# A change to a kernel

A Trainium2 kernel in raw Bass. Each change is traced through the code before it is run; then its result is given, and at the end why.

## The inputs

From the reference program:

~~~python
D_MODEL = 1024
BATCH = 1
SEQ = 1024
DEPTH = 2
DEC_BATCH = 8
DEC_SEQ = 8
PAST_LEN = 1024
PAGE_SIZE = 128
N_MIXERS = 2
N_A = (DEPTH + 1) // 2
N_B = DEPTH // 2
RW_HEAD = 64
RW_HEADS = D_MODEL // RW_HEAD
RW_DECAY_LORA = 64
RW_AAA_LORA = 64
RW_GATE_LORA = 160
RW_GN_EPS = 64e-5
ATT_GROUPS = ((128, 1), (512, 4), (2048, 16))
N_GROUPS = 3
ATT_HEADS = 8
ATT_HEAD_DIM = 64
ATT_WIDTH = ATT_HEADS * ATT_HEAD_DIM
ATT_SCALE = ATT_HEAD_DIM ** -0.5
ROT_DIM = ATT_HEAD_DIM // 4
ROPE_THETA = 500000.0
D_FF = 2816
CONV_W = 3
NORM_EPS = 1e-6
F32 = jnp.float32
kernel_name = 'hybrid_rwkv7_dilated_swa_convffn_step'
_drawn_inputs = setup_inputs
def setup_inputs(seed: int = 0) -> dict:
    key = jax.random.key(seed)
    ks = iter(jax.random.split(key, 64))
    nrm = lambda shape, scale=1.0: jax.random.normal(next(ks), shape, F32) * scale
    D = D_MODEL
    H, N = RW_HEADS, RW_HEAD
    F2 = 2 * D_FF
    wl = [min(w, PAST_LEN) for (w, _) in ATT_GROUPS]
    kvshape = lambda L: (N_B, DEC_BATCH, L, 2, ATT_HEADS, ATT_HEAD_DIM)
    return {
        'x_prompt': nrm((BATCH, SEQ, D)),
        'x_sample': nrm((DEC_BATCH, DEC_SEQ, D)),
        'state_shift': nrm((N_A, DEC_BATCH, D)),
        'state_wkv': nrm((N_A, DEC_BATCH, H, N, N), 0.3),
        'cache_kv_w128': nrm(kvshape(wl[0])),
        'cache_kv_w512': nrm(kvshape(wl[1])),
        'cache_kv_w2048': nrm(kvshape(wl[2])),
        'state_conv': nrm((DEPTH, DEC_BATCH, CONV_W - 1, F2)),
        'norm_g': 1.0 + nrm((DEPTH, 4, D), 0.05),
        'rw_mu': jax.random.uniform(next(ks), (N_A, 6, D), F32),
        'rw_wr': nrm((N_A, D, D), D ** -0.5),
        'rw_wk': nrm((N_A, D, D), D ** -0.5),
        'rw_wv': nrm((N_A, D, D), D ** -0.5),
        'rw_wo': nrm((N_A, D, D), D ** -0.5),
        'rw_w0': nrm((N_A, D), 0.5),
        'rw_w1': nrm((N_A, D, RW_DECAY_LORA), D ** -0.5),
        'rw_w2': nrm((N_A, RW_DECAY_LORA, D), 0.3 * RW_DECAY_LORA ** -0.5),
        'rw_a0': nrm((N_A, D), 0.5),
        'rw_a1': nrm((N_A, D, RW_AAA_LORA), D ** -0.5),
        'rw_a2': nrm((N_A, RW_AAA_LORA, D), 0.3 * RW_AAA_LORA ** -0.5),
        'rw_g1': nrm((N_A, D, RW_GATE_LORA), D ** -0.5),
        'rw_g2': nrm((N_A, RW_GATE_LORA, D), RW_GATE_LORA ** -0.5),
        'rw_kk': 0.85 + nrm((N_A, D), 0.05),
        'rw_ka': 1.0 + nrm((N_A, D), 0.05),
        'rw_rk': nrm((N_A, H, N), 0.1),
        'rw_lnx_g': 1.0 + nrm((N_A, D), 0.05),
        'rw_lnx_b': nrm((N_A, D), 0.02),
        'at_wqkv': nrm((N_B, D, 3 * N_GROUPS * ATT_WIDTH), D ** -0.5),
        'at_wo': nrm((N_B, ATT_WIDTH, D), ATT_WIDTH ** -0.5),
        'ff_wup': nrm((DEPTH, D, F2), D ** -0.5),
        'ff_conv_w': nrm((DEPTH, CONV_W, F2), CONV_W ** -0.5),
        'ff_conv_b': nrm((DEPTH, F2), 0.02),
        'ff_wdown': nrm((DEPTH, D_FF, D), D_FF ** -0.5),
    }
def setup_inputs(seed=0):
    import zlib
    import numpy as np
    out = dict(_drawn_inputs(seed))
    spreads = {}
    factors = {}
    for name, (base, spread) in spreads.items():
        noise = np.random.default_rng([zlib.crc32(name.encode()), seed]).standard_normal(out[name].shape)
        drawn = base * np.exp(spread * noise) if base else spread * noise
        out[name] = __import__('jax').numpy.asarray(drawn.astype(out[name].dtype))
    for name, factor in factors.items():
        out[name] = (out[name] * factor).astype(out[name].dtype)
    return out
~~~

## The kernel

This version passes the check below. Parts that the changes do not touch are left out, as marked.

~~~python
from contextlib import ExitStack
import numpy as np
import concourse.bass as bass
from concourse import mybir
F32 = mybir.dt.float32
ACT = mybir.ActivationFunctionType
ALU = mybir.AluOpType
AX = mybir.AxisListType
D, SEQ, NB, NS = 1024, 1024, 8, 8
P = 128
KT = D // P
T = SEQ + NB * NS
DFF = 2816
FT = DFF // P
PAIRS, HD, C = D // 128, 64, 64
NCH = T // C
# ... lines 17 to 19 left out
DEC = float(np.exp(-0.5))
# ... lines 21 to 23 left out
class Machine:
    def __init__(self, nc, ctx):
# ... lines 26 to 43 left out
        self.H = self.h[:, :].rearrange("p (k t) -> p k t", t=T)
# ... lines 45 to 62 left out
def rmsnorm(m, gain, src):
# ... lines 64 to 67 left out
    with ExitStack() as ctx:
# ... lines 69 to 72 left out
        def _(act):
# ... lines 74 to 78 left out
            for b, (t0, n) in enumerate(TB):
                act.activation(rs[:, 0, t0:t0 + n], m.ps[:, b, 0:n], ACT.Sqrt,
                               bias=m.eps[:, 0:1], scale=1.0 / D).then_inc(rooted, 1)
# ... lines 82 to 90 left out
        def _(dve):
# ... lines 92 to 95 left out
            for k in range(KT):
                g = m.ng[:, gain * KT + k:gain * KT + k + 1]
                dve.scalar_tensor_tensor(out=m.H[:, k, :], in0=src[:, k, :], scalar=g, in1=rs[:, 1, :],
                                         op0=ALU.mult, op1=ALU.mult).then_inc(scaled, 1)
def tail(m, a, layer, src, kt, weights, mixed, reload=None):
# ... lines 101 to 111 left out
    with ExitStack() as ctx:
        sem = lambda n: ctx.enter_context(nc.semaphore(f"t{layer}_{n}"))
# ... lines 114 to 190 left out
        def _(pe):
# ... lines 192 to 226 left out
            def expand(f, q, b):
# ... lines 228 to 235 left out
                for k in range(KT):
                    mm = pe.matmul(m.ps[:, 3 * q + b, 0:n], wt[f % 2][q][:, k, :], m.H[:, k, t0:t0 + n],
# ... lines 238 to 282 left out
        def _(act):
            def square(p, n, b, k, x):
# ... lines 285 to 291 left out
                else:
                    before = (KT - 1) * b + k - (3, 2)[n]
                    if before > 0:
                        act.wait_ge(summed[n], NSUM * p + before)
                    dst = SQ[p][n][:, slot(n, b, k), 0:w]
                return act.activation(dst, x, ACT.Square)
            def root(p, n, b):
                act.wait_ge(stat, count(p, n, b))
                act.activation(ROOT[p][n], m.ps[:, 6, 0:3], ACT.Sqrt, bias=m.eps[:, 0:1], scale=1.0 / D).then_inc(rooted, 1)
            def take(p, b, k):
# ... lines 302 to 304 left out
                out = mixed if p == 0 else m.H
                act.activation(out[:, k, t0:t0 + n], m.ps[:, u % 6, 0:n], ACT.Copy)
                square(p, 0, b, k, m.ps[:, u % 6, 0:n]).then_inc(taken, 1)
            def squares(p, b):
# ... lines 309 to 312 left out
            def collect(p):
                for b in range(NBLK):
                    for k in range(KT):
# ... lines 316 to 318 left out
                        if b and k == 2 and norms[p] == 2:
                            squares(p, b - 1)
# ... lines 321 to 324 left out
            for s in range(4):
                act.activation(hp[:, s, 0:2], m.ident[:, 0:2], ACT.Copy, scale=0.0)
            for n, (f, q, b) in enumerate(ups):
                if n == 2:
                    squares(0, 2)
# ... lines 330 to 353 left out
            if norms[1] == 2:
                squares(1, NBLK - 1)
                root(1, 1, NBLK - 1)
        @block.vector
        def _(dve):
            def add_up(p, n, b, k):
# ... lines 360 to 362 left out
                dve.drain()
# ... lines 364 to 381 left out
            def normed(p, b, gain):
                t0, w = TB[b]
                dve.wait_ge(spread, count(p, 1, b))
                for k in range(KT):
                    ins = dve.scalar_tensor_tensor(out=m.H[:, k, t0:t0 + w], in0=m.X[:, k, t0:t0 + w],
# ... lines 387 to 389 left out
            def steps(p, b, k):
                x, gains = ((mixed, (g_mix, g_pre)), (m.H, (g_ffn, g_next)))[p]
# ... lines 392 to 413 left out
            for f in range(FT):
# ... lines 415 to 419 left out
                for q, dst in enumerate((gate, cval)):
# ... lines 421 to 427 left out
                    parts = ((dst[:, 0:SEQ], lambda j: row[:, j:j + SEQ]), (sview(dst), lambda j: pview(row)[:, :, j:j + NS]))
                    for out, tap in parts:
                        dve.tensor_scalar(out, tap(0), cw(0), cw(3), ALU.mult, ALU.add)
                    for j in (1, 2):
                        for out, tap in parts:
                            dve.drain()
# ... lines 434 to 453 left out
def rwkv_inputs(m, a, scratch):
# ... lines 455 to 457 left out
    NU = 3 * PAIRS
    with ExitStack() as ctx:
        sem = lambda n: ctx.enter_context(nc.semaphore(f"in_{n}"))
# ... lines 461 to 471 left out
        prev = tiles(m.tmp, KT * L1 + 48, KT, NB)
        last = tiles(m.tmp, KT * L1 + 112, KT, 1 + NB)
        block = ctx.enter_context(nc.Block())
        @block.sync
        def _(sp):
            sp.dma_start(mu, a["mu"]).then_inc(params, 16)
            sp.dma_start(prev, a["shiftT"]).then_inc(params, 16)
# ... lines 479 to 482 left out
            sp.dma_start(a["o_shift"], last).then_inc(rows_out, 16)
# ... lines 484 to 498 left out
        def _(pool):
            pool.tensor_copy(last, m.H[:, :, SEQ - 1:T:NS]).then_inc(kept, 1)
        @block.vector
        def _(dve):
            dve.wait_ge(params, 48)
            dve.tensor_tensor(xx[:, :, 1:SEQ], m.H[:, :, 0:SEQ - 1], m.H[:, :, 1:SEQ], ALU.subtract)
            dve.tensor_scalar(xx[:, :, 0:1], m.H[:, :, 0:1], -1.0, None, ALU.mult)
            for k in range(KT):
                hs = m.H[:, k, SEQ:T].rearrange("p (b s) -> p b s", b=NB)
                xs = xx[:, k, SEQ:T].rearrange("p (b s) -> p b s", b=NB)
                dve.tensor_tensor(xs[:, :, 1:NS], hs[:, :, 0:NS - 1], hs[:, :, 1:NS], ALU.subtract)
                ins = dve.tensor_tensor(xs[:, :, 0], prev[:, k, :], hs[:, :, 0], ALU.subtract)
            ins.then_inc(shifted, 1)
            dve.wait_ge(shifted, 1)
            for j, (_n, row) in enumerate(MIXES):
                for k in range(KT):
                    if j >= 2:
                        dve.wait_ge(product, (3, 6, 12, 12 + 24, 12 + 48)[j - 2])
                    dve.scalar_tensor_tensor(out=mix[j % 2][:, k, :], in0=xx[:, k, :], scalar=mu[:, row, k:k + 1],
                                             in1=m.H[:, k, :], op0=ALU.mult, op1=ALU.add).then_inc(mixed, 1)
        @block.tensor
        def _(pe):
# ... lines 521 to 536 left out
            for j in range(3):
                with pe.Fori(0, PAIRS // 2) as i:
# ... lines 539 to 557 left out
                for s in range(2):
                    for b, (t0, n) in enumerate(TB):
                        act.wait_ge(product, i * 6 + (12 + 3 * s + b + 1))
                        act.activation(stage[:, s, t0:t0 + n], m.ps[:, 3 * s + b, 0:n], ACT.Copy).then_inc(copied, 1)
def rwkv_core(m, a, scratch):
    nc = m.nc
    PC = NCH - 1
    SC = NCH - 1
    LAST = PAIRS - 1
    PIPE = [(0, "sa", 0), (0, "sa", 1), (0, "sa", 2), (0, "kn"), (0, "bonus")]
    for i in range(PAIRS):
# ... lines 569 to 580 stand in the diff
    order = [(e[0], e[1], half) for e in PIPE for half in (e[2:] or (0, 1))]
    for n, u in enumerate(order):
        PAIR[u], FULL[u] = n % 3, n + 1
        BEFORE[u] = order[n - 3] if n >= 3 else None
        who = "a" if u[1] in BY_ACT else "d"
        counts[who] += 1
        TAKEN[u] = (who, counts[who])
    CHAIN = {}
    for n, st in enumerate(("at", "kq", "rb", "rk", "bt", "kt", "vt", "bv")):
        CHAIN[st, 0], CHAIN[st, 1] = 2 * n + 1, 2 * n + 2
    STEPS = PC
    def numbered(first, events, end):
        order = list(first)
        for i in range(PAIRS):
            order += [(i + d, n) for d, n in events if 0 <= i + d < PAIRS]
# ... lines 596 to 603 stand in the diff
        consts, zeroed, ld_k, ld_v, ld_w, ld_g, ld_s, out_s = (
            sem(n) for n in ("consts", "zeroed", "load_k", "load_v", "load_lora", "load_gate", "load_state", "state_out"))
        full, outd, outa, am = (sem(n) for n in ("psum_full", "dve_out", "act_out", "level_mask"))
        prep_d, gn_d, acts, small_ps = (sem(n) for n in ("prep_dve", "norm_dve", "act_done", "small_psum"))
        sampw, stp, std, sst, masked, done = (sem(n) for n in ("sample_w", "state_psum", "state", "sample_state", "batch_masked", "pair_done"))
        row = lambda reg, n: reg[:, n * T:(n + 1) * T]
        ch = lambda t: t.rearrange("p (c s) -> p c s", s=C)
        Rt, Qt = [row(m.x, n) for n in (0, 1, 6)], [row(m.x, n) for n in (2, 3)]
        BB = [row(m.x, n) for n in (4, 5)]
        V, G, Kk, SG, A, LS, EP, EI, B, K = (row(m.big, n) for n in (0, 1, 2, 3, 4, 5, 6, 7, 8, 9))
        SQ = row(m.big, 11)
        YTS = [m.H[:, PAIRS - 2 + n, :] for n in range(2)]
        ATc, KQc, RBc, RKc, BTc, KTc, VTc, QTc, BVc, AMc, Yc, Tc = (ch(row(r, n)) for r, n in (
            (m.big, 12), (m.big, 13), (m.big, 14), (m.big, 15), (m.big, 19), (m.big, 20), (m.big, 21),
            (m.w, 0), (m.w, 1), (m.w, 2), (m.w, 3), (m.w, 4)))
        Xc, Gc, Hc, Sc = KQc, KQc, Tc, QTc
        Ec, Nc = ch(row(m.big, 10)), ch(row(m.x, 7))
        Bc, Kc, Vc = ch(B), ch(K), ch(V)
# ... lines 622 to 633 left out
        two, bones = small(C), small(P)
# ... lines 635 to 637 left out
        lg = small(2 * P).rearrange("p (n j) -> p n j", n=2)
        pv = small(8 * PAIRS).rearrange("p (i n) -> p i n", i=PAIRS)
# ... lines 640 to 678 left out
        def wait_full(eng, i, st, half):
            eng.wait_ge(full, FULL[i, st, half])
# ... lines 681 to 685 left out
        def _(sp):
            def fetch(dst, n, signal):
                sp.dma_start(dst, scratch[n]).then_inc(signal, 16)
            sp.dma_start(lw, a["lw2"][0, :, 0:2, :]).then_inc(ld_w, 16)
            sp.dma_start(pv, a["pv"].rearrange("i p n -> p i n")).then_inc(consts, 16)
            fetch(Kk, PAIRS, ld_k)
            for t, n in ((reset, "c_reset"), (ms, "c_masks"), (two, "c_two"), (bones, "c_bones"),
                         (mean64, "c_mean64"), (rowb, "c_rowb")):
                sp.dma_start(t, a[n]).then_inc(consts, 16)
            for lo, hi in halves:
                sp.dma_start(lm[lo:hi], a["c_level"][lo:hi, :, lo:hi]).then_inc(consts, 16)
            fetch(Rt[0], 0, ld_r[0])
            fetch(V, 2 * PAIRS, ld_v)
            sp.dma_start(sbc, a["s0c"][0]).then_inc(ld_s, 16)
            wait_full(sp, 0, "sa", 2)
            sp.dma_start(lw, a["lw2"][1, :, 0:2, :]).then_inc(ld_w, 16)
            sp.dma_start(lg, a["lw2"][0, :, 2:4, :]).then_inc(ld_g, 16)
            for i in range(PAIRS):
# ... lines 704 to 725 stand in the diff
            sp.wait_ge(out_s, 16 * PAIRS)
        @block.gpsimd
        def _(pool):
            pool.memset(qm, 0.0).then_inc(zeroed, 1)
            pool.wait_ge(consts, 9 * 16)
            for i in range(PAIRS):
                for half, (c0, c1) in enumerate(((0, 8), (8, NCH))):
                    wait_taken(pool, i, "at", half)
                    pool.tensor_tensor(AMc[:, c0:c1, :], ATc[:, c0:c1, :], bc(lm[:, 0, :], c1 - c0), ALU.mult).then_inc(am, 1)
                pool.wait_ge(acts, ACTS[i, "U"])
# ... lines 736 to 739 left out
        def _(act):
            def gates(i, g):
                t0, n = TB[g]
                wait_full(act, i, "sa", g)
                for q, (dst, bias) in enumerate(((SG, PW0), (A, PA0))):
                    ins = act.activation(dst[:, t0:t0 + n], m.ps[:, 2 * PAIR[i, "sa", g] + q, 0:n], ACT.Sigmoid, bias=col(i, bias))
                ins.then_inc(outa, 1)
            def out_gate(i, half):
                wait_full(act, i, "g", half)
                act.activation(flat(G, half), flat_ps(i, "g", half), ACT.Copy).then_inc(outa, 1)
            def squares(j):
                act.wait_ge(prep_d, prepared(j, "q0"))
                act.activation(EP, Qt[j % 2], ACT.Square).then_inc(acts, 1)
            def roots(j):
                act.wait_ge(small_ps, SUMS[j, "keys"])
                act.activation(rootk, m.ps[:, 6, 0:LANE], ACT.Sqrt).then_inc(acts, 1)
            def powers(j):
                act.wait_ge(prep_d, prepared(j, "diff"))
# ... lines 758 to 765 stand in the diff
                act.activation(pend[j % 2][:, 0:PC], EP[:, C - 1:SEQ:C], ACT.Copy)
                act.activation(pend[j % 2][:, PC:PC + NB], EP[:, SEQ + NS - 1:T:NS], ACT.Copy).then_inc(acts, 1)
            def out(i, st, dst, scale=1.0):
                wait_full(act, i, st, 0)
                act.activation(octet(dst, 0), octet_ps(i, st, 0), ACT.Copy, scale=scale).then_inc(outa, 1)
                wait_full(act, i, st, 1)
                act.activation(octet(dst, 1), octet_ps(i, st, 1), ACT.Copy, scale=scale)
                act.activation(dst[:, SC, :], sample_psum(i, st), ACT.Copy, scale=scale).then_inc(outa, 1)
            def deviations(i):
                wait_taken(act, i, "mean", 1)
                act.activation(SQ, YTS[i % 2], ACT.Square).then_inc(acts, 1)
            def deviation_roots(i):
                act.wait_ge(small_ps, SUMS[i, "vars"])
                act.activation(rootv, m.ps[:, 6, 0:LANE], ACT.Sqrt, bias=m.eps[:, 1:2], scale=1.0 / HD).then_inc(acts, 1)
# ... lines 780 to 782 left out
            squares(0)
            roots(0)
            powers(0)
            inverse_powers(0)
            act.wait_ge(zeroed, 1)
            for i in range(PAIRS):
                ahead = i + 1 if i < LAST else None
                act.wait_ge(prep_d, prepared(i, "ready"))
                if ahead:
                    gates(ahead, 0)
                    gates(ahead, 1)
                out(i, "bt", BTc)
                if ahead:
                    gates(ahead, 2)
                out(i, "kt", KTc)
                out(i, "vt", VTc)
                if ahead:
                    squares(ahead)
# ... lines 801 to 815 stand in the diff
                out(i, "z2", Yc)
# ... lines 817 to 838 stand in the diff
        def _(dve):
            def normal_key(j):
                dve.wait_ge(ld_k, 16 * (j + 1))
                dve.tensor_scalar(Qt[j % 2], Kk, col(j, PKK), None, ALU.mult).then_inc(prep_d, 1)
            def decays(j):
                wait_taken(dve, j, "sa", 2)
                dve.tensor_tensor_scan(LS, reset, SG, 0.0, ALU.mult, ALU.add)
                dve.drain()
                dve.tensor_tensor(SG, LS, SG, ALU.subtract).then_inc(prep_d, 1)
            def keys(j):
                dve.tensor_scalar(EI, A, -1.0, col(j, PKA), ALU.add, ALU.mult)
                dve.drain()
                dve.scalar_tensor_tensor(out=Kk, in0=EI, scalar=1.0, in1=Kk, op0=ALU.add, op1=ALU.mult)
            def bonus_terms(j):
                dve.wait_ge(ld_r[j % 3], 16 * (j // 3 + 1))
                dve.drain()
                dve.scalar_tensor_tensor(out=EI, in0=Rt[j % 3], scalar=col(j, PRK), in1=Kk, op0=ALU.mult,
                                         op1=ALU.mult).then_inc(prep_d, 1)
            def inverse_norms(j):
                dve.wait_ge(acts, ACTS[j, "roots"])
                dve.tensor_scalar(rootk, rootk, 1e-12, None, ALU.max)
                dve.drain()
                dve.reciprocal(rootk, rootk).then_inc(prep_d, 1)
            def unit_keys(j):
                for half in range(2):
                    wait_full(dve, j, "kn", half)
                    dve.tensor_tensor(lanes(Qt[j % 2], half), lanes(Qt[j % 2], half), lanes_ps(j, "kn", half), ALU.mult).then_inc(outd, 1)
            def bonuses(j):
                dve.wait_ge(ld_v, 16 * (j + 1))
                for half in range(2):
                    wait_full(dve, j, "bonus", half)
                    dve.tensor_tensor(flat(BB[j % 2], half), flat(V, half), flat_ps(j, "bonus", half), ALU.mult).then_inc(outd, 1)
            def scale_a(j):
                wait_taken(dve, j, "kn", 1)
                dve.tensor_tensor(A, A, Qt[j % 2], ALU.mult)
            def scale_r(j):
                dve.wait_ge(acts, ACTS[j, "powers"])
                dve.tensor_tensor(Rt[j % 3], Rt[j % 3], EP, ALU.mult)
            def scale_q(j):
                dve.tensor_tensor(Qt[j % 2], Qt[j % 2], SG, ALU.mult)
# ... lines 879 to 887 stand in the diff
                dve.wait_ge(stp, i * (PC - 1) + c)
                dst = Sc[:, c, :] if c < PC - 1 else sout[:, 8, :]
                dve.scalar_tensor_tensor(out=dst, in0=m.ps[:, 7, 0:HD], scalar=pend[i % 2][:, c:c + 1],
                                         in1=Nc[:, c, :], op0=ALU.mult, op1=ALU.add).then_inc(std, 1)
            def steps(i, *sts):
                for st in sts:
                    for half in range(2):
                        if i >= 0 and CHAIN[st, half] < PC:
                            step(i, CHAIN[st, half])
            def mask(i, st, which, dst):
# ... lines 898 to 905 left out
            def add_states(i):
                YT = ch(YTS[i % 2])
                wait_taken(dve, i, "yl", 1)
                for half in range(2):
                    wait_full(dve, i, "ys", half)
                    dve.tensor_tensor(octet(YT, half), octet(YT, half), octet_ps(i, "ys", half), ALU.add).then_inc(outd, 1)
            def center(i):
                YT = YTS[i % 2]
                for half in range(2):
                    wait_full(dve, i, "mean", half)
                    dve.tensor_tensor(flat(YT, half), flat(YT, half), flat_ps(i, "mean", half), ALU.subtract).then_inc(outd, 1)
            def sample_state(i):
# ... lines 918 to 921 left out
                dve.drain()
                dve.tensor_tensor(sout[:, 0:NB, :], sout[:, 0:NB, :],
                                  pend[i % 2][:, PC:PC + NB].unsqueeze(2).broadcast_to([P, NB, HD]), ALU.mult).then_inc(sst, 1)
            def inverse_deviations(i):
                dve.wait_ge(acts, ACTS[i, "deviation_roots"])
                dve.reciprocal(rootv, rootv).then_inc(gn_d, 1)
            def normed(i):
                YT = YTS[i % 2]
                for half in range(2):
                    wait_full(dve, i, "vn", half)
                    dve.scalar_tensor_tensor(out=lanes(YT, half), in0=lanes(YT, half), scalar=col(i, PLG), in1=lanes_ps(i, "vn", half),
                                             op0=ALU.mult, op1=ALU.mult).then_inc(outd, 1)
            def finish(i):
                YT = YTS[i % 2]
                dve.drain()
                dve.scalar_tensor_tensor(out=YT, in0=YT, scalar=col(i, PLB), in1=BB[i % 2], op0=ALU.add, op1=ALU.add)
                wait_taken(dve, i, "g", 1)
                dve.drain()
                dve.tensor_tensor(m.H[:, i, :], YT, G, ALU.mult).then_inc(done, 1)
# ... lines 941 to 954 left out
            def from_one(i, st, dst):
                for half in range(2):
                    wait_full(dve, i, st, half)
                    ins = dve.tensor_tensor(octet(dst, half), bc2(two), octet_ps(i, st, half), ALU.subtract)
                    if half and st == "t0":
                        ins = dve.tensor_tensor(dst[:, SC, :], two, sample_psum(i, st), ALU.subtract)
# ... lines 961 to 977 left out
            for i in range(PAIRS):
                ahead = i + 1 if i < LAST else None
                mask(i, "at", 0, ATc)
# ... lines 981 to 987 left out
                steps(i - 1, "bt", "kt", "vt", "bv")
# ... lines 989 to 992 left out
                from_one(i, "t0", Xc)
                if ahead:
                    keys(ahead)
                for l in range(1, 6):
# ... lines 997 to 1003 left out
                    if l < 5:
                        update(i, f"x{l}", Xc)
# ... lines 1006 to 1010 left out
                update(i, "y5", Yc)
# ... lines 1012 to 1020 left out
                from_one(i, "E", Ec)
                if ahead:
                    scale_b(ahead)
                for half in range(2):
                    wait_full(dve, i, "N", half)
                    ends = pend[i % 2][:, 8 * half:8 * half + 8].rearrange("p (c e) -> p e c", e=2)
                    dve.tensor_tensor(octet(Nc, half), octet_ps(i, "N", half),
                                      ends.unsqueeze(3).broadcast_to([P, 2, 4, HD]), ALU.mult).then_inc(outd, 1)
                for half in range(2):
                    wait_full(dve, i, "RP", half)
                    r = octet(ch(Rt[i % 3]), half)
                    dve.tensor_tensor(r, r, octet_ps(i, "RP", half), ALU.subtract).then_inc(outd, 1)
                wait_taken(dve, i, "N", 1)
# ... lines 1034 to 1036 left out
            sample_state(LAST)
            for c in range(1, PC):
                step(LAST, c)
            add_states(LAST)
            center(LAST)
            inverse_deviations(LAST)
            normed(LAST)
            finish(LAST)
        @block.tensor
        def _(pe):
# ... lines 1047 to 1065 left out
            def out_gate(i, half):
                pe.wait_ge(ld_g, 16 * (i + 1))
                free(i, "g", half)
                for b in ((0, 1), (2,))[half]:
                    t0, n = TB[b]
                    pe.matmul(block_ps(i, "g", b), lg[:, 0, :], lora[:, 1, t0:t0 + n], start=True, stop=False)
                    mm = pe.matmul(block_ps(i, "g", b), lg[0:32, 1, :], lora[0:32, 2, t0:t0 + n], start=False, stop=True)
                mm.then_inc(full, 1)
# ... lines 1074 to 1084 left out
            def key_sums(j):
                pe.wait_ge(acts, ACTS[j, "squares"])
# ... lines 1087 to 1089 left out
            def key_norms(j):
                pe.wait_ge(prep_d, prepared(j, "inv"))
                spread(j, "kn", rootk)
            def bonus(j):
                pe.wait_ge(prep_d, prepared(j, "rkr"))
                project(j, "bonus", bones, EI)
            def means(i):
                wait_taken(pe, i, "ys", 1)
                project(i, "mean", mean64, YTS[i % 2])
            def var_sums(i):
                if i + 2 < PAIRS:
                    pe.wait_ge(acts, ACTS[i + 2, "roots"])
                else:
                    pe.wait_ge(sst, i + 1)
                pe.wait_ge(acts, ACTS[i, "deviations"])
                sums(SQ)
            def var_norms(i):
                pe.wait_ge(gn_d, i + 1)
                spread(i, "vn", rootv)
            def side(h, c, kind):
                return heads[h ^ (c % 2 if kind == "crossed" else 0)]
            def step(i, c):
                pe.wait_ge(std, i * STEPS + c)
# ... lines 1113 to 1120 stand in the diff
                    if before is not None:
                        before(half)
                    for c0 in range(8 * half, min(8 * half + 9, last), 2):
                        for q, (lhs, rhs) in enumerate(parts):
                            for c in range(c0, min(c0 + 2, 8 if half == 0 else last)):
                                for h in range(2):
                                    r, o = side(h, c, source), side(h, c, target)
                                    bank, col0 = place(i, st, c)
                                    mm = pe.matmul(m.ps[o, bank, col0:col0 + C], lhs[r, c, :], rhs[r, c, :] if len(rhs.shape) == 3 else rhs[r],
                                                   start=(q == 0), stop=(q == len(parts) - 1))
                    mm.then_inc(full, 1)
            def y_part(i, c, lhs, rhs, start, stop, source, width=(0, C)):
                bank, col0 = place(i, "yl", c)
                for h in range(2):
                    r, o = side(h, c, source), heads[h]
# ... lines 1136 to 1138 left out
            def y_local(i, Rch):
                for half in range(2):
                    free(i, "yl", half)
                    for c0 in range(8 * half, 8 * half + 8, 2):
                        for q, (lhs, rhs) in enumerate(((Gc, RBc), (VTc, RKc))):
                            for c in (c0, c0 + 1):
                                mm = y_part(i, c, lhs[:, c, :], rhs[:, c, :], c0 % 8 == 0 and q == 0, q == 1, "crossed")
                    if half:
                        pe.wait_ge(acts, ACTS[i, "U"])
                        for b in range(NB):
                            y_part(i, SC, sbc[:, b, :], Rch[:, SC, b * NS:(b + 1) * NS], False, False, "plain", (b * NS, (b + 1) * NS))
                        y_part(i, SC, Us, RBc[:, SC, :], False, False, "plain")
                        mm = y_part(i, SC, VTc[:, SC, :], RKc[:, SC, :], False, True, "plain")
                    mm.then_inc(full, 1)
            def y_states(i):
                pe.wait_ge(std, i * STEPS + PC - 1)
                wait_taken(pe, i, "RP", 1)
                Rch = ch(Rt[i % 3])
                for half in range(2):
                    free(i, "ys", half)
                    for c in range(8 * half, 8 * half + 8):
                        bank, col0 = place(i, "ys", c)
# ... lines 1161 to 1171 left out
            for l in range(6):
                for r in heads:
                    mm = pe.matmul(m.ps[r, 7, l * C:(l + 1) * C], lm[r, l, :], two[r], start=True, stop=True)
# ... lines 1175 to 1181 left out
            bonus(0)
            for i in range(PAIRS):
                ahead = i + 1 if i < LAST else None
                Qch, Rch = ch(Qt[i % 2]), ch(Rt[i % 3])
                pe.wait_ge(prep_d, prepared(i, "ready"))
                chunks(i, "at", [(Bc, Qch)], "plain", "crossed")
                chunks(i, "kq", [(Kc, Qch)], "plain", "crossed")
                chunks(i, "rb", [(Bc, Rch)], "plain", "crossed")
                if ahead:
                    gates(ahead, 0)
                chunks(i, "rk", [(Kc, Rch)], "plain", "crossed")
                if ahead:
                    gates(ahead, 1)
                chunks(i, "bt", [(Bc, two)], "plain", "crossed")
                if ahead:
                    gates(ahead, 2)
                chunks(i, "kt", [(Kc, two)], "plain", "crossed")
                chunks(i, "vt", [(Vc, two)], "plain", "crossed")
                chunks(i, "bv", [(KQc, VTc)], "crossed", "plain",
                       lambda half: (wait_taken(pe, i, "vt", half), wait_taken(pe, i, "kq", half)))
# ... lines 1202 to 1209 stand in the diff
                    def ready_t(half):
                        wait_taken(pe, i, f"x{l - 1}" if l > 1 else "t0", half)
# ... lines 1212 to 1227 stand in the diff
                    var_norms(i - 1)
                chunks(i, "qt", [(Qch, two)], "plain", "plain")
                chunks(i, "y5", [(Tc, Yc)], "plain", "plain", ready_x)
                pe.wait_ge(acts, ACTS[i, "queries"])
                if i:
                    pe.wait_ge(acts, ACTS[i - 1, "deviation_roots"])
                else:
                    pe.wait_ge(acts, ACTS[1, "roots"])
                pe.wait_ge(ld_s, 16 * (i + 1))
                for b in range(NB):
                    for r in heads:
                        mm = pe.matmul(m.ps[r, 6, 0:C], qm[r, b * C:(b + 1) * C], sbc[r, b, :], start=(b == 0), stop=(b == NB - 1))
                mm.then_inc(small_ps, 1)
                if ahead:
                    bonus(ahead)
# ... lines 1243 to 1259 stand in the diff
            means(LAST)
            var_sums(LAST)
            var_norms(LAST)
AO_TILE = 13
def prompt_attention(m, a, scratch):
    nc = m.nc
    SLOTS = [(i, g) for i in range(AP_) for g in range(3)]
    NSLOT = len(SLOTS)
    STEPS = [[("Q", 0)], [("Q", 1)], [("Q", 2), ("rQ", 0)], [("K", 0), ("rQ", 1)], [("K", 1), ("rQ", 2)], [("K", 2), ("rK", 0)],
             [("V", 0), ("rK", 1)], [("V", 1), ("rK", 2)], [("V", 2)], [("T", 0), ("T", 1)]]
# ... lines 1270 to 1276 left out
    with ExitStack() as ctx:
        sem = lambda n: ctx.enter_context(nc.semaphore(f"pa_{n}"))
# ... lines 1279 to 1285 left out
        Q, K, V, R, QP, COS, SIN = [bt(0), bt(4)], [bt(1), bt(5)], bt(2), bt(3), bt(6)[:, 0:SEQ], bt(20), bt(21)
        rows = {"Q": Q, "K": K, "V": [V, V]}
# ... lines 1288 to 1313 left out
        def before(g, n):
# ... lines 1315 to 1324 left out
        def _(sp):
# ... lines 1326 to 1332 left out
            for s, (i, g) in enumerate(SLOTS):
                for t, n in enumerate("QKV"):
# ... lines 1335 to 1337 left out
                    if n == "V":
                        sp.wait_ge(roped, 2 * s + 2)
                        wait_taken(sp, s, ("V", 2))
                        for k, src in enumerate((Q[s % 2], K[s % 2], V)):
                            sp.dma_start(scratch[k, i + g * 4], src[:, SEQ:T]).then_inc(kvst, 16)
                        sp.dma_start(a["o_k"][i + g * 4], K[s % 2]).then_inc(kvst, 16)
                        sp.dma_start(a["o_v"][i + g * 4], V).then_inc(kvst, 16)
            sp.wait_ge(kvst, 16 * 5 * NSLOT)
        @block.tensor
        def _(pe):
            def product(s, p, ks):
# ... lines 1349 to 1355 left out
                for k in ks:
                    mm = pe.matmul(m.ps[:, ring(s, p), 0:w], wt[t][:, k, :], m.H[:, k, t0:t0 + w], start=(k == 0), stop=(k == KT - 1))
# ... lines 1358 to 1365 left out
            def transposes(s, p):
                g = SLOTS[s][1]
                wait_taken(pe, s, ("V", 2))
                wait_taken(pe, *PIECES[NUMBER[s, p] - 2])
                for n in range(4 * p[1], 4 * p[1] + 4):
                    for half, lhs in stationary(V, g, n):
# ... lines 1372 to 1377 left out
            def advance(s, n, part):
                if s >= NSLOT:
                    return
                for p in STEPS[n]:
                    if p[0] in ("Q", "K", "V"):
# ... lines 1383 to 1387 left out
            def scores(s, n):
# ... lines 1389 to 1393 left out
                for q, kt in ((0, before(g, n)), (1, n)):
                    for h in range(2):
# ... lines 1396 to 1399 left out
                        mm = pe.matmul(m.ps[:, 2 + 2 * (n % 2) + h, q * P:(q + 1) * P], lhs, tok(K[s % 2][r], g, kt),
                                       start=True, stop=True)
                mm.then_inc(sfull, 1)
            def turn(s, n):
# ... lines 1404 to 1407 left out
                for h in range(2):
                    for q in range(2):
                        if q or before(g, n) is not None:
# ... lines 1411 to 1413 left out
            def values(s, n):
# ... lines 1415 to 1421 left out
                b4 = before(g, n)
# ... lines 1423 to 1449 left out
        def _(act):
            def take_piece(s, p):
# ... lines 1452 to 1459 left out
                if p == ("V", 0) and s:
# ... lines 1461 to 1463 left out
            def exps(s, n):
                act.wait_ge(maxed, 8 * s + n + 1)
                lo = 0 if before(SLOTS[s][1], n) is not None else P
                for h in range(2):
                    ins = act.activation(SM[n % 2][:, h, lo:2 * P], SM[n % 2][:, h, lo:2 * P], ACT.Exp,
                                         bias=nm[:, n, h:h + 1], accum_out=zz[:, n, h:h + 1])
                ins.then_inc(expd, 1)
            def take_turned(s, n):
# ... lines 1472 to 1475 left out
                lo = 0 if before(SLOTS[s][1], n) is not None else 1
                act.activation(PT[n % 2][:, :, lo:2, :], ps[:, :, lo:2, :], ACT.Copy).then_inc(pt, 1)
            def weight(i, g):
                act.wait_ge(diff, 3 * i + g + 1)
                act.activation(nmz(i, g)[:, 1, 0:SEQ], nmz(i, g)[:, 1, 0:SEQ], ACT.Exp).then_inc(wexp, 1)
            for step in STEPS:
                for p in step:
                    if p[0] in ("Q", "K", "V", "T"):
                        take_piece(0, p)
            for s, (i, g) in enumerate(SLOTS):
                for n in range(10):
# ... lines 1487 to 1492 left out
                    if s + 1 < NSLOT:
                        for p in STEPS[n]:
                            if p[0] in ("Q", "K", "V", "T"):
# ... lines 1496 to 1499 left out
        def _(dve):
            def turned(s, p):
# ... lines 1502 to 1509 left out
                dve.drain()
# ... lines 1511 to 1516 left out
                dve.drain()
            def bias(s, n):
                g = SLOTS[s][1]
                lo, k0 = (0, 0) if before(g, n) is not None else (P, 1)
# ... lines 1521 to 1537 left out
            def merge(i, n):
                N, M, Z = ([nmz(i, g)[:, c, 0:SEQ] for g in range(3)] for c in range(3))
                low = QP
                if n == 0:
                    dve.drain()
                    dve.tensor_tensor(low, M[0], M[1], ALU.min)
                    dve.drain()
                    dve.tensor_tensor(low, low, M[2], ALU.min)
                if n == 1:
                    dve.drain()
                    for g in range(3):
                        dve.tensor_tensor(M[g], low, M[g], ALU.subtract).then_inc(diff, 1)
                if n in (3, 4, 5):
                    dve.wait_ge(wexp, 3 * i + n - 2)
                    dve.tensor_tensor(N[n - 3], N[n - 3], M[n - 3], ALU.mult)
                    dve.tensor_tensor(Z[n - 3], Z[n - 3], M[n - 3], ALU.mult)
                if n in (6, 7):
                    dve.drain()
                    dve.tensor_tensor(Z[0], Z[0], Z[n - 5], ALU.add)
                    dve.tensor_tensor(N[0], N[0], N[n - 5], ALU.add)
                if n == 8:
                    dve.drain()
                    dve.reciprocal(Z[1], Z[0])
                if n == 9:
                    dve.drain()
                    dve.tensor_tensor(AO[:, i, 0:SEQ], N[0], Z[1], ALU.mult)
# ... lines 1564 to 1582 left out
def sampled_attention(m, a, scratch):
# ... lines 1584 to 1586 left out
    with ExitStack() as ctx:
        sem = lambda n: ctx.enter_context(nc.semaphore(f"sa_{n}"))
        qkv_in, base_in, zeroed, vtfull, vtaken, queries, sfull, biased, maxed, expd, inverted, ptfull, pt, ofull, otaken, turned, placed = (
            sem(n) for n in ("qkv_in", "mask_in", "zeroed", "v_psum", "v_tok", "queries", "scores", "biased", "maxed",
# ... lines 1591 to 1647 left out
        def _(pe):
# ... lines 1649 to 1653 left out
            def scores(i):
                for b in range(2):
                    pe.wait_ge(kin[b], 16 * (i + 1))
                if i == 0:
                    pe.wait_ge(queries, 1)
# ... lines 1659 to 1707 left out
        def _(act):
# ... lines 1709 to 1711 left out
            for i in range(ROUNDS):
                act.wait_ge(maxed, i + 1)
                act.activation(ss, ss, ACT.Exp, bias=nm, accum_out=zz).then_inc(expd, 1)
# ... lines 1715 to 1723 left out
                for b in range(2):
# ... lines 1725 to 1727 left out
                    act.activation(outs[:, b, :], m.ps[:, 6 + b, 0:P], ACT.Copy, scale=rz).then_inc(otaken, 1)
        @block.vector
        def _(dve):
# ... lines 1731 to 1738 left out
            ins.then_inc(queries, 1)
            dve.wait_ge(base_in, 64)
            for i in range(ROUNDS):
# ... lines 1742 to 1746 left out
                dve.drain()
# ... lines 1748 to 1765 left out
def hybrid_step(nc, a):
    rkv = nc.dram_tensor("rkv_scratch", [3 * PAIRS, P, T], F32, kind="Internal").ap()
    qkv = nc.dram_tensor("qkv_scratch", [3, 3 * AP_, P, NB * NS], F32, kind="Internal").ap()
    with ExitStack() as ctx:
# ... lines 1770 to 1774 left out
        tail(m, a, 0, m.H, KT, a["wo"], tiles(m.big, 0, KT, T), reload=a["xT"])
        prompt_attention(m, a, qkv)
        sampled_attention(m, a, qkv)
        tail(m, a, 1, tiles(m.big, AO_TILE * T, AP_, T), AP_, a["at_wo"], m.H)
# ... lines 1779 to 1843 left out
def _rwkv_arrays(inp):
# ... lines 1845 to 1852 left out
    lw2 = np.zeros((PAIRS, P, 4, P), np.float32)
    cut = lambda w: w.reshape(w.shape[0], PAIRS, P).transpose(1, 0, 2)
    lw2[:, 0:64, 0] = cut(g("rw_w2"))
    lw2[:, 64:128, 1] = cut(g("rw_a2"))
    lw2[:, :, 2] = cut(g("rw_g2")[0:P])
    lw2[:, 0:32, 3] = cut(g("rw_g2")[P:])
    r["lw2"] = lw2
    pv = np.zeros((PAIRS, P, 8), np.float32)
    for j, n in enumerate(("rw_w0", "rw_a0", "rw_kk", "rw_ka", "rw_rk", "rw_lnx_g", "rw_lnx_b")):
        pv[:, :, j] = g(n).reshape(PAIRS, P)
    r["pv"] = pv
    s0 = g("state_wkv").reshape(NB, PAIRS, 2, HD, HD).transpose(1, 2, 4, 0, 3)
    r["s0c"] = np.ascontiguousarray(s0).reshape(PAIRS, P, NB, HD)
    bd = np.zeros((PAIRS, 2, HD, NB, 2, HD), np.float32)
    for h in range(2):
        bd[:, h, :, :, h] = s0[:, h]
    r["s0bd"] = bd.reshape(PAIRS, P, NB, P)
# ... lines 1870 to 1887 left out
    cw, cb, st = (np.asarray(inp[n]) for n in ("ff_conv_w", "ff_conv_b", "state_conv"))
# ... lines 1889 to 1891 left out
    st = st.reshape(2, NB, 2, 2, FT, P)
# ... lines 1893 to 1895 left out
_OUTS = {"o_y": (P, KT, T), "o_shift": (P, KT, 1 + NB), "o_state": (PAIRS, P, 9, HD),
         "o_k": (3 * AP_, P, T), "o_v": (3 * AP_, P, T), "o_conv": (2, 2 * FT, P, 2 + 2 * NB)}
def kernel(**inputs):
# ... lines 1899 to 1911 left out
    st = o["o_state"].reshape(PAIRS, 2, HD, 9, HD).transpose(3, 0, 1, 4, 2).reshape(9, 2 * PAIRS, HD, HD)
# ... lines 1913 to 1920 left out
~~~

## The check

Each version is built for the chip and then run in the instruction-level simulator with its race detector on. The run must end, and the outputs must be finite and agree with the reference within bounds. A version can fail by a data race, a semaphore race, a deadlock, NaN or inf, wrong values, a read of memory that it has not written, or a refusal by the build. The simulator fills memory that was never written with NaN and refuses most reads of bytes that still belong to an earlier tile.

## Change 1, to the kernel above

~~~diff
--- before.py
+++ after.py
@@ -569,12 +569,14 @@
         prev, ahead = i > 0, i < LAST
         gate = [[(i + 1, "sa", g)] if ahead else [] for g in range(3)]
         PIPE += [(i, "at"), (i, "kq"), (i, "rb")] + gate[0] + [(i, "rk")] + gate[1] + [(i, "bt")] + gate[2] + [(i, "kt"), (i, "vt"), (i, "bv")]
-        PIPE += ([(i - 1, "ys")] if prev else []) + [(i, "t0")] + ([(i - 1, "g", 0)] if prev else []) + [(i, "t1"), (i, "z0")]
-        PIPE += ([(i - 1, "mean")] if prev else []) + [(i, "x1"), (i, "t2"), (i, "z1")] + ([(i + 1, "kn")] if ahead else [])
-        PIPE += [(i, "x2"), (i, "t3"), (i, "z2"), (i, "x3"), (i, "t4"), (i, "z3")] + ([(i - 1, "g", 1)] if prev else [])
-        PIPE += [(i, "x4"), (i, "t5"), (i, "z4")] + ([(i - 1, "vn")] if prev else []) + [(i, "qt"), (i, "y5")]
-        PIPE += ([(i + 1, "bonus")] if ahead else []) + [(i, "G"), (i, "H"), (i, "E"), (i, "N"), (i, "RP"), (i, "yl")]
-    PIPE += [(LAST, "g", 0), (LAST, "g", 1), (LAST, "ys"), (LAST, "mean"), (LAST, "vn")]
+        PIPE += ([(i - 1, "ys")] if prev else []) + [(i, "t0")]
+        for l in range(1, 6):
+            PIPE += [(i, f"t{l}", 0), (i, f"z{l - 1}", 0), (i, f"t{l}", 1), (i, f"z{l - 1}", 1)]
+            PIPE += [(i - 1, "mean")] if l == 1 and prev else [(i + 1, "kn")] if l == 2 and ahead else []
+            PIPE += [(i, f"x{l}")] if l < 5 else []
+        PIPE += ([(i - 1, "vn")] if prev else []) + [(i, "qt"), (i, "y5")]
+        PIPE += ([(i + 1, "bonus")] if ahead else []) + [(i, "G"), (i, "H"), (i, "g", 0), (i, "E"), (i, "N"), (i, "g", 1), (i, "RP"), (i, "yl")]
+    PIPE += [(LAST, "ys"), (LAST, "mean"), (LAST, "vn")]
     BY_ACT = {"sa", "g", "bt", "kt", "vt", "qt", "bv", "z0", "z1", "z2", "z3", "z4", "G", "H", "yl"}
     PAIR, BEFORE, FULL, TAKEN = {}, {}, {}, {}
     counts = {"d": 0, "a": 0}
@@ -596,8 +598,8 @@
         return {e: n + 1 for n, e in enumerate(order + end)}
     SUMS = numbered([(0, "levels"), (0, "keys")], [(1, "keys"), (-1, "vars"), (0, "W"), (0, "U"), (0, "samples")], [(LAST, "vars")])
     ACTS = numbered([(0, "squares"), (0, "roots"), (0, "powers"), (0, "inverses")],
-                    [(1, "squares"), (0, "queries"), (1, "roots"), (1, "powers"), (-1, "deviations"), (-1, "deviation_roots"),
-                     (1, "inverses"), (0, "U")], [(LAST, "deviations"), (LAST, "deviation_roots")])
+                    [(1, "squares"), (0, "queries"), (1, "roots"), (1, "powers"), (1, "inverses"), (-1, "deviations"),
+                     (-1, "deviation_roots"), (0, "U")], [(LAST, "deviations"), (LAST, "deviation_roots")])
     with ExitStack() as ctx:
         sem = lambda n: ctx.enter_context(nc.semaphore(f"rw_{n}"))
         ld_r = [sem(f"load_r{n}") for n in range(3)]
@@ -704,22 +706,23 @@
                 if i < LAST:
                     sp.wait_ge(prep_d, prepared(i, "ready"))
                     fetch(Kk, PAIRS + i + 1, ld_k)
-                    if i >= 2:
-                        wait_full(sp, i - 2, "ys", 1)
-                    fetch(Rt[(i + 1) % 3], i + 1, ld_r[(i + 1) % 3])
                 if i + 2 < PAIRS:
                     wait_full(sp, i + 1, "sa", 2)
                     sp.dma_start(lw, a["lw2"][i + 2, :, 0:2, :]).then_inc(ld_w, 16)
-                if i < LAST:
-                    wait_full(sp, i, "vt", 1)
-                    fetch(V, 2 * PAIRS + i + 1, ld_v)
                 if i:
                     sp.wait_ge(sst, i)
                     sp.dma_start(sbc, a["s0c"][i]).then_inc(ld_s, 16)
                     sp.wait_ge(std, i * STEPS)
                     sp.dma_start(a["o_state"][i - 1], sout).then_inc(out_s, 16)
-                    wait_full(sp, i - 1, "g", 1)
-                    sp.dma_start(lg, a["lw2"][i, :, 2:4, :]).then_inc(ld_g, 16)
+                if i < LAST:
+                    wait_full(sp, i, "t0", 1)
+                    if i >= 2:
+                        wait_full(sp, i - 2, "ys", 1)
+                    fetch(Rt[(i + 1) % 3], i + 1, ld_r[(i + 1) % 3])
+                    wait_full(sp, i, "x2", 1)
+                    fetch(V, 2 * PAIRS + i + 1, ld_v)
+                    wait_full(sp, i, "g", 1)
+                    sp.dma_start(lg, a["lw2"][i + 1, :, 2:4, :]).then_inc(ld_g, 16)
             sp.wait_ge(sst, PAIRS)
             sp.wait_ge(std, PAIRS * STEPS)
             sp.dma_start(a["o_state"][LAST], sout).then_inc(out_s, 16)
@@ -758,8 +761,7 @@
                 act.activation(EP, LS, ACT.Exp, scale=-DEC)
                 act.activation(SG, SG, ACT.Exp, scale=-DEC).then_inc(acts, 1)
             def inverse_powers(j):
-                wait_full(act, j, "bonus", 1)
-                act.activation(EI, LS, ACT.Exp, scale=DEC)
+                act.activation(LS, LS, ACT.Exp, scale=DEC)
                 act.drain()
                 if j >= 2:
                     act.wait_ge(std, (j - 1) * STEPS)
@@ -801,15 +803,12 @@
                 out(i, "bv", BVc)
                 dst = qm.rearrange("p (b x) -> p b x", x=C + NS)[:, :, 0:NS]
                 act.activation(dst, Qt[i % 2][:, SEQ:T].rearrange("p (b s) -> p b s", b=NB), ACT.Copy).then_inc(acts, 1)
-                if i >= 2:
-                    act.wait_ge(done, i - 1)
-                if i:
-                    out_gate(i - 1, 0)
                 if ahead:
                     roots(ahead)
                 out(i, "z0", Yc)
                 if ahead:
                     powers(ahead)
+                    inverse_powers(ahead)
                 out(i, "z1", Yc)
                 if i:
                     deviations(i - 1)
@@ -817,22 +816,17 @@
                 if i:
                     deviation_roots(i - 1)
                 out(i, "z3", Yc)
-                if i:
-                    out_gate(i - 1, 1)
                 out(i, "z4", Yc)
                 out(i, "qt", QTc)
-                if ahead:
-                    inverse_powers(ahead)
                 out(i, "G", Gc, scale=-1.0)
                 out(i, "H", Hc)
+                if i:
+                    act.wait_ge(done, i)
+                out_gate(i, 0)
                 act.wait_ge(small_ps, SUMS[i, "U"])
                 act.activation(Us, m.ps[:, 6, 0:HD], ACT.Copy, scale=-1.0).then_inc(acts, 1)
-                if i >= 2:
-                    act.wait_ge(done, i - 1)
+                out_gate(i, 1)
                 out(i, "yl", ch(YTS[i % 2]))
-            act.wait_ge(done, LAST)
-            out_gate(LAST, 0)
-            out_gate(LAST, 1)
             deviations(LAST)
             deviation_roots(LAST)
         @block.vector
@@ -879,9 +873,9 @@
             def scale_b(j):
                 dve.wait_ge(acts, ACTS[j, "inverses"])
                 dve.drain()
-                dve.tensor_tensor(B, A, EI, ALU.mult)
+                dve.tensor_tensor(B, A, LS, ALU.mult)
             def scale_k(j):
-                dve.tensor_tensor(K, Kk, EI, ALU.mult).then_inc(prep_d, 1)
+                dve.tensor_tensor(K, Kk, LS, ALU.mult).then_inc(prep_d, 1)
             def step(i, c):
                 if c == PC - 1 and i:
                     dve.wait_ge(out_s, 16 * i)
@@ -1113,8 +1107,8 @@
                 for r in heads:
                     mm = pe.matmul(m.ps[r, 7, 0:HD], Ec[r, c, :], Sc[r, c - 1, :], start=True, stop=True)
                 mm.then_inc(stp, 1)
-            def chunks(i, st, parts, source, target, before=None, last=NCH):
-                for half in range(2):
+            def chunks(i, st, parts, source, target, before=None, last=NCH, only=(0, 1)):
+                for half in only:
                     if i and (st, half) in CHAIN and CHAIN[st, half] < PC:
                         step(i - 1, CHAIN[st, half])
                     free(i, st, half)
@@ -1202,8 +1196,6 @@
                 if i:
                     y_states(i - 1)
                 chunks(i, "t0", [(AMc, two)], "crossed", "crossed", lambda half: pe.wait_ge(am, 2 * i + half + 1))
-                if i:
-                    out_gate(i - 1, 0)
                 if ahead:
                     key_sums(ahead)
                 for l in range(1, 6):
@@ -1212,16 +1204,15 @@
                     def ready_x(half):
                         wait_taken(pe, i, f"t{l}", half)
                         wait_taken(pe, i, f"z{l - 1}", half)
-                    chunks(i, f"t{l}", [(ATc, Xc)], "crossed", "plain", ready_t)
-                    chunks(i, f"z{l - 1}", [(Xc, two)], "crossed", "plain")
+                    for half in range(2):
+                        chunks(i, f"t{l}", [(ATc, Xc)], "crossed", "plain", ready_t, NCH, (half,))
+                        chunks(i, f"z{l - 1}", [(Xc, two)], "crossed", "plain", None, NCH, (half,))
                     if l == 1 and i:
                         means(i - 1)
                     if l == 2 and ahead:
                         key_norms(ahead)
                     if l == 3 and i:
                         var_sums(i - 1)
-                    if l == 4 and i:
-                        out_gate(i - 1, 1)
                     if l < 5:
                         chunks(i, f"x{l}", [(Yc, Tc)], "plain", "crossed", ready_x)
                 if i:
@@ -1243,17 +1234,17 @@
                 chunks(i, "G", [(Yc, BVc)], "plain", "crossed",
                        lambda half: (wait_taken(pe, i, "bv", half), wait_taken(pe, i, "y5", half)))
                 chunks(i, "H", [(Yc, QTc)], "plain", "crossed", lambda half: wait_taken(pe, i, "qt", half))
+                out_gate(i, 0)
                 pe.wait_ge(sampw, i + 1)
                 for r in heads:
                     mm = pe.matmul(m.ps[r, 6, 0:HD], Yc[r, SC, :], Ws[r], start=True, stop=True)
                 mm.then_inc(small_ps, 1)
                 chunks(i, "E", [(Hc, BTc)], "crossed", "plain", lambda half: wait_taken(pe, i, "H", half), PC)
                 chunks(i, "N", [(BTc, Gc), (KTc, VTc)], "crossed", "plain", lambda half: wait_taken(pe, i, "G", half), PC)
+                out_gate(i, 1)
                 chunks(i, "RP", [(Hc, RBc)], "crossed", "plain", None, PC)
                 y_local(i, Rch)
                 sample_states(i)
-            out_gate(LAST, 0)
-            out_gate(LAST, 1)
             for c in range(1, PC):
                 step(LAST, c)
             y_states(LAST)
~~~

### Trace

1. Hunks in order.
 - PIPE: t/z interleaved by half; `g` of pair i placed after H and after N; the end loses LAST's g.
 - ACTS: "inverses" moves ahead of the deviations.
 - Sync queue: Rt, V and lg fetches move later; lg now fetched for i+1.
 - `inverse_powers`: writes LS in place of EI, and the wait on "bonus" goes.
 - Scalar loop: `out_gate(i, …)` after H and after U with `done >= i`; `inverse_powers(ahead)` follows `powers(ahead)`.
 - `scale_b`/`scale_k`: read LS.
 - `chunks`: gains `only`.
 - Tensor loop: t/z per half, both gates moved.

2. Does the tensor order equal PIPE? For a middle pair: at, kq, rb, sa0, rk, sa1, bt, sa2, kt, vt, bv, ys(i-1), t0. Then t1h0, z0h0, t1h1, z0h1, mean(i-1), x1, t2h0, z1h0, t2h1, z1h1, kn(i+1), x2, and so on to t5/z4 with no x5. Then vn, qt, y5, bonus, G, H, g0, E, N, g1, RP, yl. The conditional `mean … else kn … else []` yields the same list. For i=0 mean, ys and vn drop on both sides; for LAST kn, sa and bonus drop. The tail is ys, mean, vn on both. FULL counts agree.

3. Taken counts. Scalar units in PIPE: sa0, sa1, bt, sa2, kt, vt, bv, z0..z4, qt, G, H, g0, g1, yl. The scalar program runs exactly that, U lying between g0 and g1. The vector units keep their former relative order, because only z and g moved among them.

4. ACTS: squares(ahead), queries, roots, powers, inverses, deviations(i-1), deviation_roots(i-1), U. The code increments: squares; the qm copy; roots; SG in powers; the second pend copy; deviations; roots; Us. Same order, so the waits by number hit the right events.

5. Half interleave: z0h0 has `None` as its wait and reads Xc half 0. t1h0 just before it ran `ready_t(0)`, "t0" taken half 0. z0h1 follows t1h1 with `ready_t(1)`. With half 0, c0 runs 0..8 and c stops at 8, so no chunk of the other half is read; half 1 takes 8..16. Tc and Yc may be overwritten by takers of half 0 while half 1 is computed, but t and z read only ATc, Xc and two. x_l then waits for t_l and z_{l-1} taken. Clean.

6. Ring frees near the gates (n-3): g0 after G1, E0 after H0, E1 after H1, N0 after g0, N1 after E0, g1 after E1, RP0 after N0, RP1 after N1, yl0 after g1, yl1 after RP0. N0 thus needs the scalar engine's g0, which needs `done >= i`, i.e. finish(i-1). Is finish(i-1) ahead of N on the vector engine? Its call is in left-out lines. finish(i-1) reads `BB[(i-1) % 2]`, and bonuses(i+1) writes the same slot, so it must precede bonuses(ahead), which by taken count precedes E. finish(i-1) itself waits g(i-1,1), taken one trip earlier. No cycle is visible. For i=0 there is no wait.

7. G: out_gate(i) overwrites G after `done >= i`, so finish(i-1) has read it. finish(i) waits g(i,1). yl writes YTS[i%2], last used by pair i-2; the earlier `done, i` wait is stronger than the removed `done, i - 1`.

8. lg: pair 0 is loaded before the loop, count 16. Sync trip i waits `wait_full(sp, i, "g", 1)` and loads i+1, count 16(i+2). The tensor engine waits 16(i+1) at pair i; pair 7 needs 128 = 1+7 loads. g1 is the last reader, so no overwrite of live data.

9. powers reads LS into EP, then rewrites SG in place; inverse_powers then rewrites LS on the same engine. The vector read of LS (`SG = LS - SG`) precedes prep_d "diff", waited in powers. The vector engine reads the result after `ACTS[j, "inverses"]`, incremented past an `act.drain()`. The next scan into LS is by the vector engine, behind scale_k. EP for the pend copies is still the power, since the next squares comes a trip later. Operand legality: SBUF fp32 in and out, same shape.

10. EI without the old wait: its writers are keys and bonus_terms on the vector engine, and its tensor reader is bonus(i+1), in trip i. keys(i+2) writes EI in trip i+1 after from_one t0, whose full count lies beyond that bonus. The "bonus" wait is no longer needed, as the scalar engine does not touch EI.

11. pend is now written earlier. For j=i+1, slot (i-1)%2 belongs to pair i-1. `std >= (j-1)*STEPS` = 16i covers its steps. Does sample_state(i-1), also a reader, come before? Its call is left out. The key sums of i+1 go through bank 6, as the samples of i-1 did; the last-pair branch of var_sums shows `sst` guarding that reuse, and lines 1087-1089 are unseen. After the loop sample_state precedes the steps, which would put it under the std wait as well. Both indications favour order; neither is a printed line. j=1 uses a fresh slot.

12. Sync queue for cycles. Trip i: ready(i), Kk, sa(i+1,2), lw, sst i, sbc, std 16i, o_state, t0(i), ys(i-2) when i >= 2, Rt, x2(i), V, g(i,1), lg. Rt is needed by bonus_terms(ahead), which uses the Kk made by keys(ahead), called after from_one t0; Rt is issued once t0 is full. The steps of i-1 end before t0 is taken. V is needed in bonuses(ahead), after y5, well past x2. The state step waits out_s 16(i-1), issued in the previous trip before its t0 wait. sbc count 16(i+1) is still issued early enough for the samples.

13. Overwrites by the fetches: Rt[(i+1)%3] was pair i-2's, last read by ys(i-2), waited. V's readers are vt(i) and bonuses(i), both before x2(i). ld_r[n] has one load in flight.

14. Scalar engine blocking: after z0 it waits powers' "diff" and std 16i. Step 15 of pair i-1 sits with bv, before t0. g0 → U → g1 matches the tensor order g0, U product, E, N, g1; y_local half 1 waits U, already past. The end needs deviations(LAST), whose mean is produced after yl is taken, and deviation_roots(LAST), behind var_sums(LAST).

15. Weighing: every order and count that is printed agrees. The riskiest new access is the in-place exponential on LS, closed against the vector engine by the `prepared(j, "diff")` wait and `ACTS[j, "inverses"]`; next is pend, closed by `act.wait_ge(std, (j - 1) * STEPS)` for the steps and only by inference for sample_state. The forecast is that this version should pass.

Verdict before the run: it passes the check (chance of passing: 86 in 100).

### Result

The version passed the check. It also gave the right result on a Trainium2 chip.

## Why change 1 passed

A near version failed with a data race:

~~~text
RaceCondition: Single-core race (core 0)
READ(sb_big) without proper synchronization with prior op WRITE(sb_big) which is Activation instruction #104, but this READ is only synchronized with Activation instructions through #102.
Prior Instruction I-984 : ACT Activation wait:S[rw_prep_dve]>=2 out=[dt.float32@sb_big_set+6528:[[23936, 128], [1, 1088]]] in=[dt.float32@sb_big_set+5440:[[23936, 128], [1, 1088]], 0, -0.6065306597126334, 0] func=ActivationFunctionType.Exp 
Current Instruction I-987 : ACT Activation out=[dt.float32@sb_tmp_set+2888:[[5216, 128], [1, 16]]] in=[dt.float32@sb_big_set+6591:[[23936, 128], [64, 16]], 0, 1, 0] func=ActivationFunctionType.Copy 
~~~

From that version to this one:

~~~diff
--- before.py
+++ after.py
@@ -763,4 +763,5 @@
             def inverse_powers(j):
                 act.activation(LS, LS, ACT.Exp, scale=DEC)
+                act.drain()
                 if j >= 2:
                     act.wait_ge(std, (j - 1) * STEPS)
~~~

The likeliest place to break was the tail of `inverse_powers`. It now runs straight after `powers(ahead)`, as it already did for pair 0. `powers` issues `act.activation(EP, LS, ACT.Exp, scale=-DEC)`. Three activations later, on the same engine, `act.activation(pend[j % 2][:, 0:PC], EP[:, C - 1:SEQ:C], ACT.Copy)` reads EP. Only `act.drain()` between them lets the written values be relied on; in the passing kernel the same line protected this read.

The near version lacks that line, and its run names the pair. I-984 writes offset 6528 = 6 × 1088, row EP. I-987 reads 6591 = 6528 + 63 with step 64, count 16: the `pend` copy. The message says the read is "only synchronized with Activation instructions through #102", while the writer is #104.

The deciding rule comes from the message: queue order on one engine does not order a read after a write. The Trainium skill's page "VectorE: DVE Perf Modes" supports it with stale reads measured on both VectorE and ScalarE. It also says that one intervening DVE op removed the VectorE case. Here two activations intervene on ScalarE; whether the chip would read stale values is not run.

Against the vector engine's accesses, the in-place write of LS holds because the SG subtraction reads LS before `prepared(j, "diff")`, and `scale_b` waits for `ACTS[j, "inverses"]`.

The trace in hindsight. Step 9 comes nearest to the deciding place, but uses `act.drain()` only for the vector engine's read of LS. It closes the `pend` copies with "EP for the pend copies is still the power", which excludes an overwrite but not an unfinished write; the drain closes that. Steps 2 to 4, 6 and 8 recount correctly: ring order, taken counts, ACTS order, and eight gate loads giving 128. Step 11 rested on the unseen place of `sample_state` and on the unseen lines 1087-1089 of the key sums, and step 6 on the unseen call of `finish`; the pass shows that the first order holds for the race detector, and that the second closes no cycle, since the run ended.

To carry over. When a change brings a ScalarE producer and its same-engine consumer closer together, or rewrites the lines around them, check that a drain or a semaphore wait stands between the write and the read, because queue order alone is refused as a race.
